# A change to a kernel

A Trainium2 kernel in Tile. Each change is traced through the code before it is run; then its result is given, and at the end why.

## The inputs

From the reference program:

~~~python
D_MODEL = 1024
BATCH = 1
SEQ = 256
DEPTH = 2
N_MIXERS = 2
N_A_LAYERS = (DEPTH + 1) // 2
N_B_LAYERS = DEPTH // 2
D_FF = ((8 * D_MODEL // 3 + 127) // 128) * 128
CHUNK = 128
A_DIM = 2 * D_MODEL
A_HEADS = 8
A_HEAD_DIM = A_DIM // A_HEADS
POOL_WINDOWS = (2, 4, 8, 16)
B_GROUPS = len(POOL_WINDOWS)
B_DIM = D_MODEL
B_GROUP_DIM = B_DIM // B_GROUPS
EPS = 1e-6
kernel_name = "hybrid_sgu_pool_macaron"
_first_inputs = setup_inputs
_narrow_inputs = setup_inputs
_drawn_inputs = setup_inputs
def setup_inputs(seed: int = 0) -> dict:
    key = jax.random.key(seed)
    ks = jax.random.split(key, 16)
    f32 = jnp.float32
    nrm = lambda k, shape, fan_in: jax.random.normal(k, shape, f32) * (fan_in ** -0.5)
    gain = lambda k, shape: 1.0 + 0.02 * jax.random.normal(k, shape, f32)
    return {
        "x": jax.random.normal(ks[0], (BATCH, SEQ, D_MODEL), f32),
        "ffn_norm": gain(ks[1], (DEPTH, 2, D_MODEL)),
        "ffn_w_in": nrm(ks[2], (DEPTH, 2, D_MODEL, 2 * D_FF), D_MODEL),
        "ffn_w_out": nrm(ks[3], (DEPTH, 2, D_FF, D_MODEL), D_FF),
        "mix_norm": gain(ks[4], (DEPTH, D_MODEL)),
        "a_w_in": nrm(ks[5], (N_A_LAYERS, D_MODEL, 2 * A_DIM), D_MODEL),
        "a_v_norm": gain(ks[6], (N_A_LAYERS, A_DIM)),
        "a_w_s": nrm(ks[7], (N_A_LAYERS, A_HEADS, CHUNK, CHUNK), CHUNK),
        "a_b_s": 1.0 + 0.02 * jax.random.normal(ks[8], (N_A_LAYERS, A_HEADS, CHUNK), f32),
        "a_w_out": nrm(ks[9], (N_A_LAYERS, A_DIM, D_MODEL), A_DIM),
        "b_w_in": nrm(ks[10], (N_B_LAYERS, D_MODEL, B_DIM), D_MODEL),
        "b_w_grp": nrm(ks[11], (N_B_LAYERS, B_GROUPS, B_GROUP_DIM, B_GROUP_DIM), B_GROUP_DIM),
        "b_scale": gain(ks[12], (N_B_LAYERS, B_DIM)),
        "b_w_out": nrm(ks[13], (N_B_LAYERS, B_DIM, D_MODEL), B_DIM),
        "final_norm": gain(ks[14], (D_MODEL,)),
    }
def setup_inputs(seed=0):
    import zlib
    import numpy as np
    out = dict(_first_inputs(seed))
    spreads = {}
    factors = {'ffn_norm': 3.848,
     'mix_norm': 3.021,
     'a_v_norm': 7.393,
     'a_b_s': 5.636,
     'b_scale': 5.43,
     'final_norm': 2.873}
    for name, (base, spread) in spreads.items():
        noise = np.random.default_rng([zlib.crc32(name.encode()), seed]).standard_normal(out[name].shape)
        drawn = base * np.exp(spread * noise) if base else spread * noise
        out[name] = __import__('jax').numpy.asarray(drawn.astype(out[name].dtype))
    for name, factor in factors.items():
        out[name] = (out[name] * factor).astype(out[name].dtype)
    return out
def setup_inputs(seed=0):
    out = dict(_narrow_inputs(seed))
    wider = {'a_v_norm': 4.45, 'a_b_s': 4.11, 'b_scale': 5.43, 'final_norm': 3.24}
    for name, times in wider.items():
        mean = out[name].mean()
        out[name] = (mean + times * (out[name] - mean)).astype(out[name].dtype)
    return out
def setup_inputs(seed=0):
    import zlib
    import numpy as np
    out = dict(_drawn_inputs(seed))
    spreads = {}
    factors = {}
    for name, (base, spread) in spreads.items():
        noise = np.random.default_rng([zlib.crc32(name.encode()), seed]).standard_normal(out[name].shape)
        drawn = base * np.exp(spread * noise) if base else spread * noise
        out[name] = __import__('jax').numpy.asarray(drawn.astype(out[name].dtype))
    for name, factor in factors.items():
        out[name] = (out[name] * factor).astype(out[name].dtype)
    return out
~~~

## The kernel

This version passes the check below. Lines that stand in the diff are not repeated here, as marked.

~~~python
import math
from contextlib import ExitStack
import numpy as np
import concourse.bass as bass
import concourse.tile as tile
from concourse import mybir
from concourse.masks import make_identity
from concourse._compat import with_exitstack
F32 = mybir.dt.float32
F32R = mybir.dt.float32r
AF = mybir.ActivationFunctionType
ALU = mybir.AluOpType
P = 128
D = 1024
S = 256
FF = 2816
DEPTH = 2
EPS = 1e-6
NT = S // P
KD = D // P
A_DIM = 2 * D
HEADS = 8
HD = A_DIM // HEADS
WINDOWS = (2, 4, 8, 16)
NG = len(WINDOWS)
GD = D // NG
NCH = FF // 256
NA = 2 * A_DIM // 512
GELU_C = math.sqrt(2.0 / math.pi)
# ... lines 30 to 42 stand in the diff
    mix_norm: bass.AP,
    a_w_in: bass.AP,
    a_v_norm: bass.AP,
    a_ws: bass.AP,
    a_bs: bass.AP,
    a_w_out: bass.AP,
    b_w_in: bass.AP,
    b_w_grp: bass.AP,
    b_scale: bass.AP,
    b_w_out: bass.AP,
    final_norm: bass.AP,
    band: bass.AP,
    inv_cnt: bass.AP,
    out: bass.AP,
):
    nc = tc.nc
    V, A, G, PE = nc.vector, nc.scalar, nc.gpsimd, nc.tensor
    const = ctx.enter_context(tc.tile_pool(name="const", bufs=1))
# ... lines 61 to 119 stand in the diff
        return o
    def scaled(a, b, name):
# ... lines 122 to 209 stand in the diff
        gs, gT, rh, r2 = {}, {}, {}, {}
        def use(c, t, ps):
# ... lines 212 to 239 stand in the diff
        G.dma_start(bs, a_bs[j])
        G.affine_select(
# ... lines 242 to 257 stand in the diff
                V.tensor_tensor(s2, ms, q, op=ALU.add)
                ms = s2
            hr2 = tiny.tile([P, 1], F32, name="hr2")
# ... lines 261 to 349 stand in the diff
                c, cs = g // 2, slice((g % 2) * 256 + m * P, (g % 2) * 256 + (m + 1) * P)
                PE.matmul(ps[:, m, :], lhsT=ph[c, 0][:, cs], rhs=bm[g][:, 0:S], start=True, stop=False)
# ... lines 352 to 365 stand in the diff
                    base = g * 512 + k * 256 + m * P
                    w_h, w_l = gh[:, base:base + P], gl[:, base:base + P]
                    mm3(ps[:, m, :], w_h, w_l, pool[g][0][:, k, :], pool[g][1][:, k, :], k == 0, k == 1)
            h, l = g_tile("gh"), g_tile("gl")
# ... lines 370 to 420 stand in the diff
    t = np.arange(S)
    for g, w in enumerate(WINDOWS):
        cnt = np.minimum(t + 1, w)
        inv[g] = (1.0 / cnt).astype(np.float32)
        s = np.arange(S)[:, None]
        full = ((s <= t[None]) & (s > t[None] - w)).astype(np.float32)
        full -= np.diag(cnt).astype(np.float32)
        m[:, g, :S] = full[:P]
        m[:, g, S:] = full[P:, P:]
    return m, inv.reshape(-1)
def _layout(inputs):
# ... lines 432 to 437 stand in the diff
    def rows(w, n):
        k = w.shape[-2] // 256
        return w.reshape(n, k, 2, P, D).transpose(0, 1, 3, 2, 4).reshape(n, k, P, 2048)
    def cols(w):
        n, c = w.shape[0], w.shape[-1] // 512
        return w.reshape(n, 2, 4, P, c, 512).transpose(0, 4, 1, 3, 2, 5).reshape(n, c, 2, P, 2048)
    o["ffn_w_out"] = rows(a["ffn_w_out"], 2 * DEPTH)
    o["mix_norm"] = a["mix_norm"]
    w = a["a_w_in"]
    o["a_w_in"] = cols(np.concatenate([w[..., A_DIM:], w[..., :A_DIM]], axis=-1))
    o["a_v_norm"] = a["a_v_norm"]
    o["a_w_s"] = a["a_w_s"].transpose(0, 3, 1, 2)
    o["a_b_s"] = a["a_b_s"].transpose(0, 2, 1)
    o["a_w_out"] = rows(a["a_w_out"], a["a_w_out"].shape[0])
    o["b_w_in"] = cols(a["b_w_in"])
    n = a["b_w_grp"].shape[0]
    o["b_w_grp"] = a["b_w_grp"].reshape(n, NG, 2, P, GD).transpose(0, 3, 1, 2, 4).reshape(n, P, 2048)
    o["b_scale"] = a["b_scale"].reshape(n, KD, P).transpose(0, 2, 1)
    o["b_w_out"] = rows(a["b_w_out"], n)
    o["final_norm"] = a["final_norm"]
    o["band"], o["inv_cnt"] = _band()
    return {k: np.ascontiguousarray(v) for k, v in o.items()}
def kernel(**inputs):
    import concourse.bacc as _bacc
    from concourse.bass_utils import run_bass_kernel_spmd as _run
    nc = _bacc.Bacc("TRN2", target_bir_lowering=False, num_devices=1)
    arrays, args = {}, []
    for name, a in _layout(inputs).items():
# ... lines 466 to 472 stand in the diff
~~~

## The check

Each version is built for the chip and then run in the instruction-level simulator with its race detector on. The run must end, and the outputs must be finite and agree with the reference within bounds. A version can fail by a data race, a semaphore race, a deadlock, NaN or inf, wrong values, a read of memory that it has not written, or a refusal by the build. The simulator fills memory that was never written with NaN and refuses most reads of bytes that still belong to an earlier tile. Tile gives a tile its slot at its first write; tiles of one tag take their slots in the order in which the code first writes them, while other ready work may be reordered; a deadlock over slots is found when the kernel is built.

## Change 1, to the kernel above

~~~diff
--- before.py
+++ after.py
@@ -30,13 +30,14 @@
 RAW_BUFS = 2
 W_BUFS = 5
 LAG = 2
-TURN = 5
-T2K = 9
+PACE = 3
+T2K = 8
 @with_exitstack
 def trunk_kernel(
     ctx: ExitStack,
     tc: tile.TileContext,
     x_in: bass.AP,
+    ffn_norm0: bass.AP,
     ffn_norm: bass.AP,
     ffn_w_in: bass.AP,
     ffn_w_out: bass.AP,
@@ -61,59 +62,115 @@
     rawp = ctx.enter_context(tc.tile_pool(name="rawp", bufs=RAW_BUFS))
     wp = ctx.enter_context(tc.tile_pool(name="wp", bufs=W_BUFS))
     hp = ctx.enter_context(tc.tile_pool(name="hp", bufs=1))
-    gp = ctx.enter_context(tc.tile_pool(name="gp", bufs=22))
+    gp = ctx.enter_context(tc.tile_pool(name="gp", bufs=24))
     tmp = ctx.enter_context(tc.tile_pool(name="tmp", bufs=2))
     tiny = ctx.enter_context(tc.tile_pool(name="tiny", bufs=4))
     pm = ctx.enter_context(tc.tile_pool(name="pm", bufs=6, space=bass.MemoryType.PSUM))
     pt = ctx.enter_context(tc.tile_pool(name="pt", bufs=2, space=bass.MemoryType.PSUM))
     x = [const.tile([P, D], F32, name=f"x{t}") for t in range(NT)]
-    for t in range(NT):
-        nc.sync.dma_start(x[t], x_in[t * P:(t + 1) * P, :])
     ident = const.tile([P, P], F32, name="ident")
-    make_identity(nc, ident)
     neg_half = const.tile([P, 1], F32, name="neg_half")
-    G.memset(neg_half, -0.5)
+    gcol = const.tile([P, KD], F32, name="gcol")
+    fl = "p k t -> p (k t)"
     def f32(ap):
         return ap.bitcast(F32)
-    def load_raw(src):
-        raw = rawp.tile([P, 2048], F32, name="raw", tag="raw")
-        nc.sync.dma_start(raw, src)
-        return raw
-    def load(src):
-        raw = load_raw(src)
-        hi = wp.tile([P, 2048], F32R, name="whi", tag="whi")
-        lo = wp.tile([P, 2048], F32R, name="wlo", tag="wlo")
-        for h in range(2):
-            c = slice(h * 1024, (h + 1) * 1024)
-            A.copy(hi[:, c], raw[:, c])
-            V.tensor_tensor(lo[:, c], raw[:, c], f32(hi[:, c]), op=ALU.subtract)
-        return hi, lo
-    def load_gain(src):
-        g = tmp.tile([P, D], F32, name="gain", tag="gain")
-        G.dma_start(g, src.partition_broadcast(P))
-        return g
+    def t2k(name):
+        return tmp.tile([P, 512], F32, name=name, tag="t2k", bufs=T2K)
+    def g_tile(name, cols=None):
+        return gp.tile(cols or [P, 2, S], F32R, name=name, tag="g2k")
     pending = []
-    in_pending = [False]
+    state = {"in": False, "cool": 0, "hush": 0, "loaded": 0, "unit": 0, "piece": 0, "taken": 0, "free": 0}
     def later(n, fn):
         pending.append([n, fn])
     def tick(flush=False):
-        if in_pending[0]:
+        if state["in"]:
             return
-        in_pending[0] = True
+        state["in"] = True
         for p in pending:
             p[0] -= 1
+        state["cool"] -= 1
+        state["hush"] -= 1
         while True:
             due = [p for p in pending if flush or p[0] <= 0]
             if not due:
                 break
             pending.remove(due[0])
             due[0][1]()
-        in_pending[0] = False
+        pump()
+        state["in"] = False
     def mm3(acc, ah, al, bh, bl, start, stop):
         PE.matmul(acc, lhsT=ah, rhs=bh, start=start, stop=False)
         PE.matmul(acc, lhsT=ah, rhs=bl, start=False, stop=False)
         PE.matmul(acc, lhsT=al, rhs=bh, start=False, stop=stop)
         tick()
+    units = []
+    for i in range(DEPTH):
+        j = i // 2
+        units += [ffn_w_in[2 * i, c, u] for c in range(NCH) for u in range(2)]
+        units += [ffn_w_out[2 * i, u] for u in range(NCH)]
+        if i % 2 == 0:
+            units += [a_w_in[j, c, u] for c in range(NA) for u in range(2)]
+            units += [a_w_out[j, u] for u in range(A_DIM // 256)]
+        else:
+            units += [b_w_in[j, 0, u] for u in range(2)] + [b_w_grp[j]]
+            units += [b_w_in[j, 1, u] for u in range(2)]
+            units += [b_w_out[j, u] for u in range(4)]
+        units += [ffn_w_in[2 * i + 1, c, u] for c in range(NCH) for u in range(2)]
+        units += [ffn_w_out[2 * i + 1, u] for u in range(NCH)]
+    raws, ws_ = {}, {}
+    def fetch(parts=1):
+        n = state["loaded"]
+        if n == len(units):
+            return
+        state["loaded"] += 1
+        raws[n] = rawp.tile([P, 2048], F32, name="raw", tag="raw")
+        w = 2048 // parts
+        for q in range(parts):
+            nc.sync.dma_start(raws[n][:, q * w:(q + 1) * w], units[n][:, q * w:(q + 1) * w])
+    def pieces(n):
+        return 4 if n < 2 else 2
+    def split_piece(now=False):
+        n, q = state["unit"], state["piece"]
+        if q == 0:
+            ws_[n] = tuple(wp.tile([P, 2048], F32R, name=f"w{e}", tag=f"w{e}") for e in ("hi", "lo"))
+        (hi, lo), raw = ws_[n], raws[n]
+        w = 2048 // pieces(n)
+        c = slice(q * w, (q + 1) * w)
+        A.copy(hi[:, c], raw[:, c])
+        last = q + 1 == pieces(n)
+        state["unit"], state["piece"] = (n + 1, 0) if last else (n, q + 1)
+        def low():
+            V.tensor_tensor(lo[:, c], raw[:, c], f32(hi[:, c]), op=ALU.subtract)
+            if last:
+                fetch()
+        if now:
+            low()
+        else:
+            later(2, low)
+    def ahead():
+        return state["unit"] < min(len(units), state["free"] + W_BUFS)
+    def pump():
+        if state["cool"] <= 0 and state["hush"] <= 0 and ahead():
+            split_piece()
+            state["cool"] = PACE
+    def take():
+        n = state["taken"]
+        state["taken"] += 1
+        while state["unit"] <= n:
+            assert state["unit"] < state["free"] + W_BUFS
+            split_piece()
+        return (n,) + ws_[n]
+    done = set()
+    def release(w):
+        def f():
+            done.add(w[0])
+            while state["free"] in done:
+                state["free"] += 1
+        later(1, f)
+    def load_gain(src):
+        g = tmp.tile([P, D], F32, name="gain", tag="gain")
+        G.dma_start(g, src.partition_broadcast(P))
+        return g
     def rsqrt(ms, tag):
         o = tiny.tile([P, 1], F32, name=tag, tag=tag, bufs=2)
         G.tensor_tensor(o, ms, neg_half, op=ALU.pow)
@@ -122,88 +179,109 @@
         o = tiny.tile([P, 1], F32, name=name)
         V.tensor_scalar(o, a, b, None, op0=ALU.mult)
         return o
-    def split(ps, hi, lo):
+    def split(ps, hi, lo, gap=1):
         A.copy(hi, ps)
-        V.tensor_tensor(lo, ps, f32(hi), op=ALU.subtract)
-    def rstd(t):
-        parts = []
-        for h in range(2):
-            c = slice(h * 512, (h + 1) * 512)
-            sq = tmp.tile([P, 512], F32, name="sq", tag="t2k", bufs=T2K)
-            a = tiny.tile([P, 1], F32, name="ssq", bufs=6)
-            A.activation(sq, x[t][:, c], AF.Square, scale=1.0 / 32.0, accum_out=a)
-            parts.append(a)
+        low = lambda: V.tensor_tensor(lo, ps, f32(hi), op=ALU.subtract)
+        if gap:
+            later(gap, low)
+        else:
+            low()
+    def square(t, c):
+        sq = t2k("sq")
+        a = tiny.tile([P, 1], F32, name="ssq", bufs=6)
+        A.activation(sq[:, :c.stop - c.start], x[t][:, c], AF.Square, scale=1.0 / 32.0, accum_out=a)
+        return a
+    def rstd(t, parts):
         ms = tiny.tile([P, 1], F32, name="ms")
         V.tensor_scalar(ms, parts[0], parts[1], EPS, op0=ALU.add, op1=ALU.add)
         return rsqrt(ms, f"rstd{t}")
     def norm_T(gain):
-        hh = [hp.tile([P, KD, P], F32R, name=f"hh{t}", tag=f"hh{t}") for t in range(NT)]
-        hl = [hp.tile([P, KD, P], F32R, name=f"hl{t}", tag=f"hl{t}") for t in range(NT)]
-        hT = [[hh[t], hl[t], None] for t in range(NT)]
+        hT = [[None, None, None] for _ in range(NT)]
+        ssq = {0: [], 1: []}
+        def tiles(t, h):
+            if h == 0:
+                for e, n in enumerate(("hh", "hl")):
+                    hT[t][e] = hp.tile([P, KD, P], F32R, name=f"{n}{t}", tag=f"{n}{t}")
+            return hT[t][:2]
+        def stat(t, h):
+            ssq[t].append(square(t, slice(h * 512, (h + 1) * 512)))
+            if h == 1:
+                later(2, lambda: hT[t].__setitem__(2, rstd(t, ssq[t])))
+        def first(t, h):
+            ps = pt.tile([P, 512], F32, name="tp", tag="tp")
+            for e in range(4):
+                k = 4 * h + e
+                PE.transpose(ps[:, e * P:(e + 1) * P], x[t][:, k * P:(k + 1) * P], ident)
+            hh, hl = tiles(t, h)
+            for e in range(4):
+                k = 4 * h + e
+                p_, g_ = ps[:, e * P:(e + 1) * P], gcol[:, k:k + 1]
+                A.activation(hh[:, k, :], p_, AF.Copy, scale=g_)
+                V.scalar_tensor_tensor(hl[:, k, :], p_, g_, f32(hh[:, k, :]), op0=ALU.mult, op1=ALU.subtract)
         def half(t, h):
             c = slice(h * 512, (h + 1) * 512)
-            xs = tmp.tile([P, 512], F32, name="xs", tag="t2k", bufs=T2K)
-            V.tensor_tensor(xs, x[t][:, c], gain[:, c], op=ALU.mult)
+            xs = t2k("xs")
+            V.tensor_tensor(xs, x[t][:, c], gain[0][:, c], op=ALU.mult)
+            state["hush"] = 4
             def turn():
                 ps = pt.tile([P, 512], F32, name="tp", tag="tp")
                 for k in range(4):
                     PE.transpose(ps[:, k * P:(k + 1) * P], xs[:, k * P:(k + 1) * P], ident)
                 ks = slice(4 * h, 4 * h + 4)
-                fl = "p k t -> p (k t)"
-                split(ps, hh[t][:, ks, :].rearrange(fl), hl[t][:, ks, :].rearrange(fl))
-                if h == 1:
-                    hT[t][2] = rstd(t)
-            later(TURN + 2 * h, turn)
-        return half, hT
-    def proj_in(units, hT, use):
-        for c in range(len(units)):
-            w = [load(u) for u in units[c]]
+                hh, hl = tiles(t, h)
+                split(ps, hh[:, ks, :].rearrange(fl), hl[:, ks, :].rearrange(fl))
+                later(2, lambda: stat(t, h))
+            later(3, turn)
+        return half, first, stat, hT
+    def proj_in(chunks, hT, use, first=False):
+        for c in range(chunks):
+            w = []
             for t in range(NT):
                 ps = pm.tile([P, 512], F32, name="mm", tag="mm")
                 for k in range(KD):
-                    wh, wl = w[k // 4]
+                    if len(w) <= k // 4:
+                        w.append(take())
+                    _, wh, wl = w[k // 4]
                     cs = slice((k % 4) * 512, (k % 4 + 1) * 512)
                     mm3(ps, hT[t][0][:, k, :], hT[t][1][:, k, :], wh[:, cs], wl[:, cs], k == 0, k == KD - 1)
+                    if t == NT - 1 and k % 4 == 3:
+                        release(w[k // 4])
                 use(c, t, ps)
-    def proj_out(units, lhs, scale, half, tail=False):
-        n = len(units)
+    def proj_out(n, lhs, scale, half, tail=False):
         acc = [[pm.tile([P, 512], F32, name="mm", tag="mm") for _ in range(2)] for _ in range(NT)]
         w = []
-        def part(u, t, hs=(0, 1)):
-            hi, lo = w[u]
+        def part(u, t, h, a=0, b=512):
+            while len(w) <= u:
+                w.append(take())
+            _, hi, lo = w[u]
             for j in range(2):
-                for h in hs:
-                    ah, al = lhs(2 * u + j, t)
-                    cs = slice(j * 1024 + h * 512, j * 1024 + (h + 1) * 512)
-                    mm3(acc[t][h], ah, al, hi[:, cs], lo[:, cs], u == 0 and j == 0, u == n - 1 and j == 1)
-        def finish(t, hs=(0, 1)):
-            for h in hs:
-                c = slice(h * 512, (h + 1) * 512)
-                V.scalar_tensor_tensor(x[t][:, c], acc[t][h], scale(t), x[t][:, c], op0=ALU.mult, op1=ALU.add)
-                half(t, h)
+                ah, al = lhs(2 * u + j, t)
+                cs = slice(j * 1024 + h * 512 + a, j * 1024 + h * 512 + b)
+                mm3(acc[t][h][:, a:b], ah, al, hi[:, cs], lo[:, cs], u == 0 and j == 0, u == n - 1 and j == 1)
+        def finish(t, h, a=0, b=512):
+            c = slice(h * 512 + a, h * 512 + b)
+            V.scalar_tensor_tensor(x[t][:, c], acc[t][h][:, a:b], scale(t), x[t][:, c], op0=ALU.mult, op1=ALU.add)
+            half(t, h)
         for u in range(n - LAG):
-            w.append(load(units[u]))
             for t in range(NT):
-                part(u, t)
-        for u in range(n - LAG, n):
-            w.append(load(units[u]))
-            part(u, 0)
-        finish(0)
-        for hs in ((0,), (1,)) if tail else ((0, 1),):
-            for u in range(n - LAG, n):
-                part(u, 1, hs)
-            finish(1, hs)
-    def norm_after(gain_src):
-        return norm_T(load_gain(gain_src))
-    def g_tile(name):
-        return gp.tile([P, 2, S], F32R, name=name, tag="g2k")
+                for h in range(2):
+                    part(u, t, h)
+            release(w[u])
+        for t in range(NT):
+            for h in range(2):
+                cuts = ((0, 256), (256, 512)) if tail and t == NT - 1 and h == 1 else ((0, 512),)
+                for a, b in cuts:
+                    for u in range(n - LAG, n):
+                        part(u, t, h, a, b)
+                        if t == NT - 1 and h == 1 and b == 512:
+                            release(w[u])
+                    finish(t, h, a, b)
     def transpose_pair(srcs):
         ps = pt.tile([P, 2, S], F32, name="tp", tag="tp")
         for t in range(NT):
             for j in range(2):
                 PE.transpose(ps[:, j, t * P:(t + 1) * P], srcs[t][:, j * P:(j + 1) * P], ident)
         hi, lo = g_tile("gh"), g_tile("gl")
-        fl = "p k t -> p (k t)"
         split(ps.rearrange(fl), hi.rearrange(fl), lo.rearrange(fl))
         return hi, lo
     def ffn(i, hT, half, tail=False):
@@ -212,28 +290,26 @@
             if c == 0:
                 r = hT[t][2]
                 rh[t], r2[t] = scaled(r, 0.5, f"rh{t}"), scaled(r, r, f"r2{t}")
-            th = tmp.tile([P, 256], F32, name="th", tag="c1k", bufs=4)
+            th = tmp.tile([P, 256], F32, name="th", tag="c1k", bufs=2)
             A.activation(th, ps[:, 0:256], AF.Tanh, scale=rh[t])
-            s = tmp.tile([P, 256], F32, name="s", tag="c1k", bufs=4)
-            V.scalar_tensor_tensor(s, th, 1.0, ps[:, 0:256], op0=ALU.add, op1=ALU.mult)
-            g = tmp.tile([P, 256], F32, name="g", tag="g1k", bufs=4)
-            V.scalar_tensor_tensor(g, s, r2[t], ps[:, 256:512], op0=ALU.mult, op1=ALU.mult)
-            gs[c, t] = g
+            def mul():
+                s = tmp.tile([P, 256], F32, name="s", tag="c1k", bufs=2)
+                V.scalar_tensor_tensor(s, th, 1.0, ps[:, 0:256], op0=ALU.add, op1=ALU.mult)
+                g = tmp.tile([P, 256], F32, name="g", tag="g1k", bufs=4)
+                V.scalar_tensor_tensor(g, s, r2[t], ps[:, 256:512], op0=ALU.mult, op1=ALU.mult)
+                gs[c, t] = g
+            later(1, mul)
             if t == NT - 1:
-                later(TURN, lambda: turn(c))
+                later(5, lambda: turn(c))
         def turn(c):
             gT[c] = transpose_pair([gs[c, 0], gs[c, 1]])
-        proj_in([[ffn_w_in[i, c, u] for u in range(2)] for c in range(NCH)], hT, use)
+        proj_in(NCH, hT, use)
         def lhs(k, t):
             hi, lo = gT[k // 2]
             return hi[:, k % 2, t * P:(t + 1) * P], lo[:, k % 2, t * P:(t + 1) * P]
-        proj_out([ffn_w_out[i, u] for u in range(NCH)], lhs, lambda t: 0.25, half, tail)
-    def mixer_a(j, hT, half):
-        vn_g = []
-        for h in range(2):
-            t_ = tmp.tile([P, D], F32, name="gain", tag="gain")
-            G.dma_start(t_, a_v_norm[j, h * D:(h + 1) * D].partition_broadcast(P))
-            vn_g.append(t_)
+        proj_out(NCH, lhs, lambda t: 0.25, half, tail)
+    def prep_a(j):
+        vn = load_gain(a_v_norm[j, 0:D])
         wm = tmp.tile([P, HEADS, P], F32, name="wm", tag="wm", bufs=1)
         G.dma_start(wm, a_ws[j])
         bs = tiny.tile([P, HEADS], F32, name="bs", bufs=1)
@@ -242,16 +318,26 @@
             out=wm, in_=wm, compare_op=ALU.is_ge, fill=0.0, base=0,
             pattern=[[0, HEADS], [1, P]], channel_multiplier=-1,
         )
-        r, vs, ssq, yT, ws, k_sq, k_th = {}, {}, {0: [], 1: []}, {}, {}, {}, {}
-        def gelu2(ps, t, o):
-            a = tmp.tile([P, 512], F32, name="ga", tag="t2k", bufs=T2K)
+        return [vn], wm, bs
+    def mixer_a(j, hT, half, prep, next_gain):
+        vn_g, wm, bs = prep
+        vn_g.append(load_gain(a_v_norm[j, D:2 * D]))
+        r, vs, ssq, yT, ws, k_sq, k_th, rv = {}, {}, {0: [], 1: []}, {}, {}, {}, {}, {}
+        def gelu2(ps, t, o, after=None):
+            a, b, th = t2k("ga"), t2k("gb"), t2k("gt")
             A.activation(a, ps, AF.Square, scale=k_sq[t])
-            b = tmp.tile([P, 512], F32, name="gb", tag="t2k", bufs=T2K)
-            V.scalar_tensor_tensor(b, a, 1.0, ps, op0=ALU.add, op1=ALU.mult)
-            th = tmp.tile([P, 512], F32, name="gt", tag="t2k", bufs=T2K)
-            A.activation(th, b, AF.Tanh, scale=k_th[t])
-            V.scalar_tensor_tensor(o, th, 1.0, ps, op0=ALU.add, op1=ALU.mult)
-        def gate_weights(t):
+            def s1():
+                V.scalar_tensor_tensor(b, a, 1.0, ps, op0=ALU.add, op1=ALU.mult)
+                later(1, s2)
+            def s2():
+                A.activation(th, b, AF.Tanh, scale=k_th[t])
+                later(1, s3)
+            def s3():
+                V.scalar_tensor_tensor(o, th, 1.0, ps, op0=ALU.add, op1=ALU.mult)
+                if after:
+                    later(1, after)
+            later(1, s1)
+        def v_scale(t):
             ms = ssq[t][0]
             for q in ssq[t][1:]:
                 s2 = tiny.tile([P, 1], F32, name="ssum")
@@ -261,89 +347,108 @@
             V.tensor_scalar(hr2, r[t], r[t], 0.5, op0=ALU.mult, op1=ALU.mult)
             m = tiny.tile([P, 1], F32, name="msv")
             V.tensor_scalar(m, ms, hr2, EPS, op0=ALU.mult, op1=ALU.add)
-            rv = rsqrt(m, "rv")
-            o = tiny.tile([P, 1], F32, name="rvr")
-            V.tensor_scalar(o, rv, r[t], 0.5, op0=ALU.mult, op1=ALU.mult)
-            ws[t] = []
-            for q in range(2):
-                wsh = gp.tile([P, 4, P], F32R, name="wsh", tag="g2k")
-                wsl = gp.tile([P, 4, P], F32R, name="wsl", tag="g2k")
-                A.activation(wsh, wm[:, 4 * q:4 * q + 4, :], AF.Copy, scale=o)
-                V.scalar_tensor_tensor(wsl, wm[:, 4 * q:4 * q + 4, :], o, f32(wsh), op0=ALU.mult, op1=ALU.subtract)
-                ws[t] += [(wsh[:, e, :], wsl[:, e, :]) for e in range(4)]
+            q = rsqrt(m, "rv")
+            def fin():
+                rv[t] = tiny.tile([P, 1], F32, name=f"rvr{t}", bufs=1)
+                V.tensor_scalar(rv[t], q, r[t], 0.5, op0=ALU.mult, op1=ALU.mult)
+                later(0, lambda: gate_weights(t, 0))
+            later(1, fin)
+        def gate_weights(t, q):
+            wsh, wsl = g_tile("wsh", [P, 4, P]), g_tile("wsl", [P, 4, P])
+            A.activation(wsh, wm[:, 4 * q:4 * q + 4, :], AF.Copy, scale=rv[t])
+            for e in range(4):
+                ws[t, 4 * q + e] = wsh[:, e, :], wsl[:, e, :]
+            def low():
+                V.scalar_tensor_tensor(wsl, wm[:, 4 * q:4 * q + 4, :], rv[t], f32(wsh), op0=ALU.mult, op1=ALU.subtract)
+            later(1, low)
         def use(c, t, ps):
             if c == 0:
                 r[t] = hT[t][2]
                 k_sq[t] = scaled(r[t], math.sqrt(0.044715), f"ksq{t}")
                 k_th[t] = scaled(r[t], GELU_C, f"kth{t}")
             if c < 4:
-                v = tmp.tile([P, 512], F32, name="v", tag="t2k", bufs=T2K)
-                gelu2(ps, t, v)
-                sq = tmp.tile([P, 512], F32, name="sq", tag="t2k", bufs=T2K)
-                a = tiny.tile([P, 1], F32, name="ssv", bufs=8)
-                A.activation(sq, v, AF.Square, scale=1.0 / 64.0, accum_out=a)
-                ssq[t].append(a)
-                vg = tmp.tile([P, 512], F32, name="vg", tag="t2k", bufs=T2K)
-                V.tensor_tensor(vg, v, vn_g[c // 2][:, (c % 2) * 512:(c % 2 + 1) * 512], op=ALU.mult)
-                vh = gp.tile([P, 512], F32R, name="vh", tag="g2k")
-                vl = gp.tile([P, 512], F32R, name="vl", tag="g2k")
-                split(vg, vh, vl)
-                vs[c, t] = vh, vl
-                if c == 3:
-                    gate_weights(t)
+                v = t2k("v")
+                def after():
+                    sq = t2k("sq")
+                    a = tiny.tile([P, 1], F32, name="ssv", bufs=8)
+                    A.activation(sq, v, AF.Square, scale=1.0 / 64.0, accum_out=a)
+                    ssq[t].append(a)
+                    vg = t2k("vg")
+                    G.tensor_tensor(vg, v, vn_g[c // 2][:, (c % 2) * 512:(c % 2 + 1) * 512], op=ALU.mult)
+                    vh, vl = g_tile("vh", [P, 512]), g_tile("vl", [P, 512])
+                    later(2, lambda: split(vg, vh, vl))
+                    vs[c, t] = vh, vl
+                    if c == 3:
+                        later(1, lambda: v_scale(t))
+                gelu2(ps, t, v, after)
                 return
             q = c - 4
-            u = tmp.tile([P, 512], F32, name="u", tag="t2k", bufs=T2K)
+            u = us[q, t] = t2k("u")
             gelu2(ps, t, u)
+            if t == 0 and q == 1:
+                for t_ in range(NT):
+                    later(1 + t_, lambda t_=t_: gate_weights(t_, 1))
+                later(4, next_gain)
+            if t == NT - 1:
+                for t_ in range(NT):
+                    later(4 + t_, lambda t_=t_: gate(q, t_))
+                later(10, lambda: turn(2 * q))
+                later(12, lambda: turn(2 * q + 1))
+        us, ys = {}, {}
+        def gate(q, t):
             vh, vl = vs[q, t]
             pg = pt.tile([P, 512], F32, name="tp", tag="tp")
             for e in range(2):
                 cs = slice(e * HD, (e + 1) * HD)
-                mm3(pg[:, cs], *ws[t][2 * q + e], vh[:, cs], vl[:, cs], True, True)
-            for e in range(2):
-                hd = 2 * q + e
-                cs = slice(e * HD, (e + 1) * HD)
-                y = tmp.tile([P, HD], F32, name="y", tag="g1k", bufs=4)
-                V.scalar_tensor_tensor(y, pg[:, cs], bs[:, hd:hd + 1], u[:, cs], op0=ALU.add, op1=ALU.mult)
-                ys[hd, t] = y
-            if t == NT - 1:
-                later(8, lambda: turn(2 * q))
-                later(10, lambda: turn(2 * q + 1))
-        ys = {}
+                mm3(pg[:, cs], *ws[t, 2 * q + e], vh[:, cs], vl[:, cs], True, True)
+            def mul():
+                for e in range(2):
+                    hd = 2 * q + e
+                    cs = slice(e * HD, (e + 1) * HD)
+                    y = tmp.tile([P, HD], F32, name="y", tag="g1k", bufs=4)
+                    V.scalar_tensor_tensor(y, pg[:, cs], bs[:, hd:hd + 1], us[q, t][:, cs], op0=ALU.add, op1=ALU.mult)
+                    ys[hd, t] = y
+            later(2, mul)
         def turn(hd):
             yT[hd] = transpose_pair([ys[hd, 0], ys[hd, 1]])
-        proj_in([[a_w_in[j, c, u] for u in range(2)] for c in range(NA)], hT, use)
+        proj_in(NA, hT, use)
         def lhs(k, t):
             hi, lo = yT[k // 2]
             return hi[:, k % 2, t * P:(t + 1) * P], lo[:, k % 2, t * P:(t + 1) * P]
         half_r = {t: scaled(r[t], 0.5, f"hr{t}") for t in range(NT)}
-        proj_out([a_w_out[j, u] for u in range(A_DIM // 256)], lhs, lambda t: half_r[t], half)
-    def mixer_b(j, hT, half):
-        bm = []
-        for g in range(NG):
-            braw = tmp.tile([P, 384], F32, name="braw", tag="t2k", bufs=T2K)
-            nc.sync.dma_start(braw, band[:, g, :])
-            b = gp.tile([P, 384], F32R, name="bm", tag="g2k")
-            A.copy(b, braw)
-            bm.append(b)
+        proj_out(A_DIM // 256, lhs, lambda t: half_r[t], half)
+    def prep_b(j):
+        braw = tmp.tile([P, NG, 384], F32, name="braw", tag="wm", bufs=1)
+        G.dma_start(braw, band)
+        sc = tiny.tile([P, KD], F32, name="sc", bufs=1)
+        G.dma_start(sc, b_scale[j])
+        return braw, sc
+    def mixer_b(j, hT, half, prep, next_gain):
+        braw, sc = prep
         ic = tmp.tile([P, NG, S], F32, name="gain", tag="gain")
         G.dma_start(ic.rearrange("p g t -> p (g t)"), inv_cnt.partition_broadcast(P))
-        sc = tiny.tile([P, KD], F32, name="sc", bufs=1)
-        G.dma_start(sc, b_scale[j])
+        later(3, next_gain)
+        bm = []
+        def bands():
+            for g in range(NG):
+                b = g_tile("bm", [P, 384])
+                A.copy(b, braw[:, g, :])
+                bm.append(b)
+        later(10, bands)
         ph, plo = {}, {}
         def use(c, t, ps):
-            h = gp.tile([P, 512], F32R, name="ph", tag="g2k")
-            l = gp.tile([P, 512], F32R, name="pl", tag="g2k")
+            h, l = g_tile("ph", [P, 512]), g_tile("pl", [P, 512])
             r = hT[t][2]
             A.activation(h, ps, AF.Copy, scale=r)
-            V.scalar_tensor_tensor(l, ps, r, f32(h), op0=ALU.mult, op1=ALU.subtract)
             ph[c, t], plo[c, t] = h, l
+            later(1, lambda: V.scalar_tensor_tensor(l, ps, r, f32(h), op0=ALU.mult, op1=ALU.subtract))
             if t == NT - 1:
                 for e in range(2):
                     later(3 + e, lambda g=2 * c + e: pools(g))
-                    later(8 + e, lambda g=2 * c + e: group(g))
-        pool, yT = {}, {}
-        gh, gl = load(b_w_grp[j])
+                    later(8 + 2 * e, lambda g=2 * c + e: group(g))
+            if c == 0 and t == NT - 1:
+                grp.append(take())
+        pool, yT, grp = {}, {}, []
         def pools(g):
             ps = pt.tile([P, 2, S], F32, name="tp", tag="tp")
             for m in range(2):
@@ -352,14 +457,14 @@
                 PE.matmul(ps[:, m, :], lhsT=plo[c, 0][:, cs], rhs=bm[g][:, 0:S], start=False, stop=False)
                 PE.matmul(ps[:, m, P:S], lhsT=ph[c, 1][:, cs], rhs=bm[g][:, S:S + P], start=False, stop=False)
                 PE.matmul(ps[:, m, P:S], lhsT=plo[c, 1][:, cs], rhs=bm[g][:, S:S + P], start=False, stop=True)
-            pf = tmp.tile([P, 2, S], F32, name="pf", tag="t2k", bufs=T2K)
+            pf = t2k("pf").rearrange("p (k t) -> p k t", k=2)
             for m in range(2):
                 V.tensor_tensor(pf[:, m, :], ps[:, m, :], ic[:, g, :], op=ALU.mult)
             h, l = g_tile("qh"), g_tile("ql")
-            fl = "p k t -> p (k t)"
-            split(pf.rearrange(fl), h.rearrange(fl), l.rearrange(fl))
+            later(1, lambda: split(pf.rearrange(fl), h.rearrange(fl), l.rearrange(fl)))
             pool[g] = h, l
         def group(g):
+            _, gh, gl = grp[0]
             ps = pt.tile([P, 2, S], F32, name="tp", tag="tp")
             for m in range(2):
                 for k in range(2):
@@ -370,51 +475,91 @@
             for m in range(2):
                 s_ = sc[:, 2 * g + m:2 * g + m + 1]
                 A.activation(h[:, m, :], ps[:, m, :], AF.Copy, scale=s_)
-                V.scalar_tensor_tensor(l[:, m, :], ps[:, m, :], s_, f32(h[:, m, :]), op0=ALU.mult, op1=ALU.subtract)
+            def low():
+                for m in range(2):
+                    s_ = sc[:, 2 * g + m:2 * g + m + 1]
+                    V.scalar_tensor_tensor(l[:, m, :], ps[:, m, :], s_, f32(h[:, m, :]), op0=ALU.mult, op1=ALU.subtract)
+            later(1, low)
             yT[g] = h, l
+            if g == NG - 1:
+                release(grp[0])
         def lhs(k, t):
             hi, lo = yT[k // 2]
             return hi[:, k % 2, t * P:(t + 1) * P], lo[:, k % 2, t * P:(t + 1) * P]
-        proj_in([[b_w_in[j, c, u] for u in range(2)] for c in range(2)], hT, use)
-        proj_out([b_w_out[j, u] for u in range(4)], lhs, lambda t: 1.0, half)
-    def final_after(gain_src):
-        gain = load_gain(gain_src)
-        xg = {}
+        proj_in(2, hT, use)
+        proj_out(4, lhs, lambda t: 1.0, half)
+    def final_norm_of(gain):
+        xg, ssq = {}, {0: [], 1: []}
         def half(t, h):
-            c = slice(h * 512, (h + 1) * 512)
-            xg[t, h] = tmp.tile([P, 512], F32, name="xs", tag="t2k", bufs=T2K)
-            V.tensor_tensor(xg[t, h], x[t][:, c], gain[:, c], op=ALU.mult)
-            if h == 0:
+            last = t == NT - 1
+            n = len(ssq[t])
+            c = [slice(0, 512), slice(512, 768) if last else slice(512, 1024), slice(768, 1024)][n]
+            ssq[t].append(square(t, c))
+            done = n == (2 if last else 1)
+            xg[t, n] = t2k("xs")
+            if not done:
+                V.tensor_tensor(xg[t, n][:, :c.stop - c.start], x[t][:, c], gain[0][:, c], op=ALU.mult)
+                if n == 1:
+                    e = tiny.tile([P, 1], F32, name="sse")
+                    V.tensor_tensor(e, ssq[t][0], ssq[t][1], op=ALU.add)
+                    ssq[t][0] = e
                 return
-            r = rstd(t)
-            for h in range(2):
-                c = slice(h * 512, (h + 1) * 512)
-                o = tmp.tile([P, 512], F32, name="o", tag="t2k", bufs=T2K)
-                if h == 0:
-                    A.activation(o, xg[t, h], AF.Copy, scale=r)
-                else:
-                    V.tensor_scalar(o, xg[t, h], r, None, op0=ALU.mult)
-                nc.sync.dma_start(out[t * P:(t + 1) * P, c], o)
+            r = rstd(t, [ssq[t][0], ssq[t][n]])
+            o = [t2k("o") for _ in range(n + 1)]
+            q = [slice(0, 512), slice(512, 768) if last else slice(512, 1024), slice(768, 1024)]
+            A.activation(o[0], xg[t, 0], AF.Copy, scale=r)
+            nc.scalar.dma_start(out[t * P:(t + 1) * P, q[0]], o[0])
+            if last:
+                V.tensor_scalar(o[1][:, 0:256], xg[t, 1][:, 0:256], r, None, op0=ALU.mult)
+                V.scalar_tensor_tensor(o[1][:, 256:512], x[t][:, c], r, gain[0][:, c], op0=ALU.mult, op1=ALU.mult)
+            else:
+                V.scalar_tensor_tensor(o[1], x[t][:, c], r, gain[0][:, c], op0=ALU.mult, op1=ALU.mult)
+            nc.sync.dma_start(out[t * P:(t + 1) * P, 512:1024], o[1])
         return half
-    with tc.manual_schedule(engines={mybir.EngineType.PE}):
-        half, hT = norm_after(ffn_norm[0, 0])
+    E = mybir.EngineType
+    with tc.manual_schedule(engines={E.PE, E.Activation, E.DVE, E.Pool, E.SP}):
+        for h in range(2):
+            nc.sync.dma_start(x[0][:, h * 512:(h + 1) * 512], x_in[0:P, h * 512:(h + 1) * 512])
+        nc.scalar.dma_start(gcol, ffn_norm0)
+        fetch(4)
+        fetch(4)
+        nc.sync.dma_start(x[1], x_in[P:2 * P, :])
+        make_identity(nc, ident)
+        G.memset(neg_half, -0.5)
+        _, first, stat, hT = norm_T(None)
+        first(0, 0)
+        split_piece(True)
+        first(0, 1)
+        for _ in range(7):
+            split_piece(True)
+        for h in range(2):
+            later(6 + h, lambda h=h: first(1, h))
         for t in range(NT):
-            for h in range(2):
-                half(t, h)
-        tick(flush=True)
+            later(3 + 6 * t, lambda t=t: [stat(t, h) for h in range(2)])
+        def gain_of(src):
+            g = []
+            return g, lambda: g.append(load_gain(src))
+        prep = []
         for i in range(DEPTH):
-            half, nxt = norm_after(mix_norm[i])
+            g, get = gain_of(mix_norm[i])
+            half, _, _, nxt = norm_T(g)
+            later(30, get)
+            later(60, lambda: prep.append((prep_a if i % 2 == 0 else prep_b)(i // 2)))
             ffn(2 * i, hT, half)
             hT = nxt
-            half, nxt = norm_after(ffn_norm[i, 1])
-            (mixer_a if i % 2 == 0 else mixer_b)(i // 2, hT, half)
+            g, get = gain_of(ffn_norm[i, 1])
+            half, _, _, nxt = norm_T(g)
+            (mixer_a if i % 2 == 0 else mixer_b)(i // 2, hT, half, prep[i], get)
             hT = nxt
+            g, get = gain_of(ffn_norm[i + 1, 0] if i + 1 < DEPTH else final_norm)
+            later(30, get)
             if i + 1 < DEPTH:
-                half, nxt = norm_after(ffn_norm[i + 1, 0])
+                half, _, _, nxt = norm_T(g)
             else:
-                half, nxt = final_after(final_norm), None
+                half, nxt = final_norm_of(g), None
             ffn(2 * i + 1, hT, half, tail=i + 1 == DEPTH)
             hT = nxt
+        tick(flush=True)
 def _band():
     m = np.zeros((P, NG, 384), np.float32)
     inv = np.zeros((NG, S), np.float32)
@@ -432,6 +577,7 @@
     a = {k: np.asarray(v) for k, v in inputs.items()}
     o = {}
     o["x"] = a["x"].reshape(S, D)
+    o["ffn_norm0"] = a["ffn_norm"][0, 0].reshape(KD, P).T
     o["ffn_norm"] = a["ffn_norm"]
     w = a["ffn_w_in"].reshape(2 * DEPTH, 2, 4, P, 2, NCH, 256)
     o["ffn_w_in"] = w.transpose(0, 5, 1, 3, 2, 4, 6).reshape(2 * DEPTH, NCH, 2, P, 2048)
@@ -466,7 +612,7 @@
         arrays[f"in_{name}"] = a
         args.append(nc.dram_tensor(f"in_{name}", a.shape, mybir.dt.from_np(a.dtype), kind="ExternalInput").ap())
     args.append(nc.dram_tensor("out_0", (S, D), F32, kind="ExternalOutput").ap())
-    with tile.TileContext(nc, schedule_with_timeline_sim=True) as tc:
+    with tile.TileContext(nc) as tc:
         trunk_kernel(tc, *args)
     r = _run(nc, [arrays], core_ids=[0])
     return r.results[0]["out_0"].reshape(1, S, D)
~~~

### Trace

1. Hunks in order.
- Constants: `T2K` 9→8, `PACE = 3`; new argument `ffn_norm0`.
- `gp` 22→24; new `gcol`; weight stream `units`/`fetch`/`split_piece`/`take`/`release` on tags `raw` (2 slots), `whi`/`wlo` (5).
- `split` defers `lo`; `norm_T` gains `first`, `stat`; `proj_out` cuts `acc[1][1]` (PSUM tag `mm`) into columns 0:256 and 256:512 when `tail`.
- `ffn`: tag `c1k` 4→2, `mul` deferred.
- `prep_a`, `mixer_a`: deferred chains on `t2k`, `g2k`, `tp`.
- `prep_b`, `mixer_b`, `pools`, `group`: `braw` on tag `wm`, deferred splits.
- `final_norm_of`, driver with all five engines in `manual_schedule`.
- `_layout` adds `ffn_norm0`; `TileContext` loses the timeline option.

2. Mechanics. `tick` runs after each `mm3`; nested ticks return at once; `later(n)` fires n ticks on. Tile derives dependencies from trace order, so a read traced before a deferred write reads unwritten bytes.

3. Weight stream. Does `split_piece` meet an unfetched `raws[n]`? `fetch(4)` twice loads units 0 and 1; the last `low` of unit n fetches n+2, for units 0 and 1 at once (`split_piece(True)`), for later units two ticks after its copy. The pump needs 6 ticks per unit (2 pieces × `PACE`). `proj_in` and `proj_out` each consume a unit per 12 `mm3`, so the pump runs ahead, bounded by `free + W_BUFS`. Mixer b consumes 2 + 1 + 2 units over 64 ticks; `grp` is held until `group(3)`, about 10 ticks into `proj_out`. With `grp` as unit G, `free` stalls at G and the pump reaches G+4, the second `b_w_out` unit. `part(0)` lasts 8 ticks; `take` of G+4 comes at tick 8, of G+5 at tick 16. `group(3)` fires at tick 10 and releases at 11, when `free` jumps past G+3. G+5 pieces go at ticks 11 and 14, the last `low` at 16, before `part(2,0,0)` at 17. Tight, and the assert holds.

4. Correction to step 3: a `part` is 2 `mm3`, and there are 4 parts per unit, so `proj_out` consumes a unit per 8 ticks, not 12. That still exceeds the pump's 6. In mixer b, `lhs(2)` needs `yT[1]` and `lhs(4)` needs `yT[2]` at tick 16; `group(2)` fires at 8, `group(3)` at 10 with `low` at 11, needed at u=3, tick 18. Written in time.

5. Start. `first(0,h)` writes `hT[0]` before `proj_in`; `first(1,h)` fires at ticks 6 and 7, t=1 starts at tick 8. `stat(0)` at 3 gives rstd at 5, read by `use(0,0)` at 8; `stat(1)` at 9 gives 11, read at 16. `gcol[p,k]` = `ffn_norm[0,0][k*128+p]`, matching transposed chunk k. `gcol` is written by its DMA before `first`. One PSUM tensor input per DVE op. Closed.

6. Norm handover. `finish(1,1)` is the last act of `proj_out`; `turn` +3, `lo` +4, `stat` +5, rstd +7. The next `proj_in` reads `hT[1]` from tick 8, and `hT[1][2]` at 16. `finish(0,1)` lies 8 ticks earlier, so `hT[0]` is complete. Old `hh`/`hl` readers ended with the earlier `proj_in`.

7. `c1k` with 2 slots: `th`, then `s` a tick later reading `th`; the next `th` reuses the first slot after `s` was traced. No cycle. `turn(10)` fires 5 ticks into `proj_out`, needed at u=10. `g1k`: `g[c,0]`, `g[c,1]` are read at +5, before `g[c+1,0]` at +9.

8. Mixer a timing from `use(3,1)` at T: s3 T+3, `after` T+4, `v_scale` T+5, `fin` and `gate_weights(1,0)` T+6, `low` T+7. `gate(0,·)` fires at T+20, T+21. Heads 4–7 are made after `use(5,0)`, first used at q=2. `turn(7)` fires 12 ticks into `proj_out`; `lhs(14)` is needed near tick 48. A full count of `g2k` and `t2k` over 24 and 8 slots is not formed here; a slot deadlock or a space refusal remains possible (`gp` +4 KiB, `t2k` −2 KiB, `c1k` −2 KiB, `wm` +2 KiB, `gcol`).

9. The tail cut. Last ffn: n = 11, `LAG` = 2, `acc[1][1]` is one `[P,512]` fp32 tile, one bank. In `for u in range(n - LAG)`, `part(u,1,1)` uses a=0, b=512; `start` is `u == 0 and j == 0` only. So one start clears the bits and sets all 512 columns. The cuts then run u = 9, 10 on `[:, 0:256]` with `stop` at `u == n - 1 and j == 1`, then u = 9, 10 on `[:, 256:512]` with `start` False. Does the second cut overwrite its partial sum? The Trainium skill's page "PSUM — Partial Sum Buffer" states that a first matmul clears the bits, that the last flag has no observable effect on hardware, and that hardware allows a synchronised read mid-group. By that page the second cut accumulates on the chip. The DVE read in `finish(1,1,0,256)` shares the bank with the following matmuls; both are on one tile, traced in order, and Tile serialises them. `cs` = `j*1024 + 512 + a` to `+ b` matches the columns.

10. `final_norm_of`. t=0: n=0 squares 0:512, writes `xg[0,0]`; n=1 squares 512:1024, done; `xg[0,1]` is created, never written or read. `o[0]`, `o[1]` are written whole and stored. t=1: n=0 0:512; n=1 512:768, `xg[1,1][:, :256]`, `e` sums; n=2 c=768:1024, `rstd(t,[e, ssq[2]])`. `o[1][:,0:256]` and `[:,256:512]` are both written; `o[2]` and `xg[1,2]` are unused. Each `square` follows the `finish` of its columns. Sum of (x/32)² gives the mean over 1024. `t2k` live at the end: `xg[1,0]`, `xg[1,1]`, `o`s, `sq`, within 8. How the builder treats a never-written tile is not in the printed lines; no slot is taken without a write.

11. Tag `gain`, 2 slots. Ffn 0: `mix_norm` at tick 30, `vn` first half at 60. `mixer_a` loads the second half after `finish(1,1)` traced the last `mix_norm` reader. `next_gain` at `use(5,0)`+4 takes the first `vn` slot, last read at c=1. The tick-30 load in ffn 1 takes the second `vn` slot. Ffn 2: `mix_norm[1]` replaces `ffn_norm[0,1]`, finished. `ic` replaces `ffn_norm[1,0]`, finished; `next_gain` at +3 replaces `mix_norm[1]`, whose last `xs` read is traced; `final_norm` replaces `ic` after `pools`. The lambda's `i` is still current at tick 60. `braw` waits for `wm`, whose readers are past. `bands` at 10 precedes `pools(0)` at 19.

12. `pools(g)` at +3+e, copy +1, `lo` +2, so `lo` lands at +5, +6; `group` reads at +8, +10. `G.tensor_tensor(vg, ...)` has SBUF operands only. `tp` in `pools`: two slots, each freed by the `pf` multiplies. `ph`'s `l` at +1 precedes +3.

13. Weighing. No fault certain on every schedule was found. The riskiest new access is the second tail cut onto `acc[1][1]`; next is unit G+5, whose `low` precedes its reader narrowly. With five engines in fixed order, a slot deadlock on `t2k` or `g2k` is the main residual risk, then an SBUF refusal. The forecast is a pass.

Verdict before the run: it passes the check (chance of passing: 62 in 100).

### Result

The version read memory that it had not written, or went out of bounds.

~~~text
RuntimeError: Attempt to read data for sbuf tensor wlo_6024 (id: 987) accessed memory that's potentially conflicting with
  - wlo_5695 (line 135, id: 943)
~~~

## Why change 1 failed

Another version passed the same check. Against the failing version (the hunks that bear on the fault; 2 others are left out):

~~~diff
--- before.py
+++ after.py
@@ -143,10 +143,14 @@
             V.tensor_tensor(lo[:, c], raw[:, c], f32(hi[:, c]), op=ALU.subtract)
             if last:
                 fetch()
+        lows.append(low)
+        later(2, lambda: run_lows(low))
         if now:
-            low()
-        else:
-            later(2, low)
+            run_lows(low)
+    lows = []
+    def run_lows(upto):
+        while upto in lows:
+            lows.pop(0)()
     def ahead():
         return state["unit"] < min(len(units), state["free"] + W_BUFS)
     def pump():
@@ -159,8 +163,11 @@
         while state["unit"] <= n:
             assert state["unit"] < state["free"] + W_BUFS
             split_piece()
+            forced.append(n)
+        if lows and state["unit"] - n < 2:
+            run_lows(lows[-1])
         return (n,) + ws_[n]
-    done = set()
+    done, forced = set(), []
     def release(w):
         def f():
             done.add(w[0])
~~~

The matmul reads `wlo` before its write is traced. `split_piece` defers it with `later(2, low)`, and `take` returns `ws_[n]` without running pending `low`s.

A hand count (not run) puts it in mixer b's `proj_out(4, ...)`. Call `grp` unit G, so `b_w_out` is G+3 to G+6.
- `free` stays at G until `group(3)` at tick 10, whose release fires at 11.
- With `PACE = 3`, G+5 splits at ticks 11 and 14. G+6's first piece splits at 17, its `low` due at 19.
- The `LAG` loop takes G+5 after tick 16 and G+6 after tick 18.
- The 19th `mm3` reads `lo[:, 0:512]` as `rhs=bl` ahead of tick 19. The forced second piece is late too: its `low` fires at tick 20, after the 20th `mm3` reads columns 1024:1536.

Likely `wlo_6024` is G+6 and `wlo_5695` is G+2, four units back, since G was held until `group(3)`.

The rule, from the code and the message: a tile's write must be traced before its first read. In the passing kernel `load` traced the subtract before returning.

The repair queues each `low` in `lows`, and `if lows and state["unit"] - n < 2: run_lows(lows[-1])` traces them inside `take`. That cures the order. A chip would multiply by an earlier unit's low part; the size of that error is not run.

The trace in hindsight. Step 3 reached the place and stopped one unit short: "G+5 pieces go at ticks 11 and 14, the last `low` at 16, before `part(2,0,0)` at 17. Tight, and the assert holds." G+6 was never counted. Step 4 then leaned on an average, "That still exceeds the pump's 6", while itself dating u=3 at tick 18. It assumed 8 ticks between takes, but `for u in range(n - LAG, n): part(u, t, h, a, b)` takes the last two units 2 ticks apart. One more pump step gives G+6's first piece at 17 and its `low` at 19. The assert guards slots only; `split_piece()` in `take` runs with `now=False`.

Other false counts in step 3: `proj_in` uses two units per 16 `mm3`, not one per 12, and mixer b's `proj_in` lasts 32 ticks, not 64. Step 13 inherited the gap.

To carry over. Where a change defers a tile's write through a tick queue, count the write's tick against the first read for every unit after a stall of the prefetch, up to the last one. Check too whether the fallback path that forces the work also flushes the deferred write.
